# A change to a kernel

A Trainium2 kernel in Tile for eight cores. Each change is traced through the code before it is run; then its result is given, and at the end why.

## The inputs

From the reference program:

~~~python
D_MODEL = 1024
BATCH = 1
SEQ = 256
DEPTH = 2
N_MIXERS = 2
N_RG_LAYERS = (DEPTH + 1) // 2
N_AT_LAYERS = DEPTH // 2
NORM_EPS = 1e-6
LRU_WIDTH = D_MODEL
LRU_N_BLOCKS = 4
LRU_BLOCK_W = LRU_WIDTH // LRU_N_BLOCKS
CONV_WIDTH = 4
LRU_C = 8.0
A_MIN, A_MAX = 0.9, 0.999
ATT_WIDTH = D_MODEL
N_HEADS = 8
HEAD_DIM = ATT_WIDTH // N_HEADS
ROT_DIM = HEAD_DIM // 4
ROPE_THETA = 500000.0
MOBA_BLOCK = 256
MOBA_TOPK = 3
Q_CHUNK = 16
kernel_name = "hybrid_rglru_moba_gated"
_drawn_inputs = setup_float32
def setup_float32(seed: int = 0) -> dict:
    key = jax.random.key(0)
    ks = jax.random.split(key, 20)
    na, nb = N_RG_LAYERS, N_AT_LAYERS
    f32 = jnp.float32
    def nrm(k, shape, fan_in):
        return jax.random.normal(k, shape, f32) * (fan_in ** -0.5)
    a_c = jax.random.uniform(ks[9], (na, LRU_WIDTH), f32, A_MIN, A_MAX)
    a0 = a_c ** (1.0 / LRU_C)
    lam = jnp.log(a0) - jnp.log1p(-a0)
    return {
        "x": jax.random.normal(ks[0], (BATCH, SEQ, D_MODEL), f32),
        "rg_norm": 1.0 + 0.02 * jax.random.normal(ks[1], (na, D_MODEL), f32),
        "rg_w_in": nrm(ks[2], (na, D_MODEL, 2 * LRU_WIDTH), D_MODEL),
        "rg_conv_w": nrm(ks[3], (na, CONV_WIDTH, LRU_WIDTH), CONV_WIDTH),
        "rg_conv_b": 0.01 * jax.random.normal(ks[4], (na, LRU_WIDTH), f32),
        "rg_w_rgate": nrm(ks[5], (na, LRU_N_BLOCKS, LRU_BLOCK_W, LRU_BLOCK_W), LRU_BLOCK_W),
        "rg_b_rgate": 0.01 * jax.random.normal(ks[6], (na, LRU_N_BLOCKS, LRU_BLOCK_W), f32),
        "rg_w_igate": nrm(ks[7], (na, LRU_N_BLOCKS, LRU_BLOCK_W, LRU_BLOCK_W), LRU_BLOCK_W),
        "rg_b_igate": 0.01 * jax.random.normal(ks[8], (na, LRU_N_BLOCKS, LRU_BLOCK_W), f32),
        "rg_lambda": lam,
        "rg_w_out": nrm(ks[10], (na, LRU_WIDTH, D_MODEL), LRU_WIDTH),
        "at_norm": 1.0 + 0.02 * jax.random.normal(ks[11], (nb, D_MODEL), f32),
        "at_w_in": nrm(ks[12], (nb, D_MODEL, 4 * ATT_WIDTH), D_MODEL),
        "at_w_out": nrm(ks[13], (nb, ATT_WIDTH, D_MODEL), ATT_WIDTH),
        "final_norm": 1.0 + 0.02 * jax.random.normal(ks[14], (D_MODEL,), f32),
    }
def setup_float32(seed=0):
    import zlib
    import numpy as np
    out = dict(_drawn_inputs(seed))
    spreads = {}
    factors = {'rg_norm': 6.063,
     'rg_b_rgate': 8.0,
     'rg_b_igate': 8.0,
     'at_norm': 8.0,
     'final_norm': 2.879}
    for name, (base, spread) in spreads.items():
        noise = np.random.default_rng([zlib.crc32(name.encode()), seed]).standard_normal(out[name].shape)
        drawn = base * np.exp(spread * noise) if base else spread * noise
        out[name] = __import__('jax').numpy.asarray(drawn.astype(out[name].dtype))
    for name, factor in factors.items():
        out[name] = (out[name] * factor).astype(out[name].dtype)
    return out
def setup_inputs():
    return {k: jnp.asarray(v).astype(jnp.bfloat16) for k, v in setup_float32(0).items()}
~~~

## The kernel

This version passes the check below.

~~~python
import contextlib
import math
import numpy as np
import concourse.bass as bass
from concourse import mybir
AF = mybir.ActivationFunctionType
OP = mybir.AluOpType
AX = mybir.AxisListType
BF = mybir.dt.bfloat16
F32 = mybir.dt.float32
HF = mybir.dt.float16
ALL8 = ("core_a", "core_b", "hbm")
PAIR = ("core_a", "core_b")
def input_shard_spec():
    return {
        "rg_conv_w": (None, None, PAIR),
        "rg_conv_b": (None, PAIR),
        "rg_w_rgate": (None, PAIR, None, "hbm"),
        "rg_b_rgate": (None, PAIR, "hbm"),
        "rg_w_igate": (None, PAIR, None, "hbm"),
        "rg_b_igate": (None, PAIR, "hbm"),
        "rg_lambda": (None, ALL8),
        "rg_w_out": (None, None, ALL8),
        "at_norm": (None, ALL8),
        "at_w_out": (None, None, ALL8),
        "final_norm": (ALL8,),
    }
def rope_tables():
    pos = np.arange(256, dtype=np.float32)
    inv = np.float32(500000.0) ** (-np.arange(0, 32, 2, dtype=np.float32) / np.float32(32))
    ang = (pos[:, None] * inv[None, :]).astype(np.float32)
    c, s = np.cos(ang).T, np.sin(ang).T
    t = np.zeros((32, 512), np.float16)
    t[0:16, 0:256] = c
    t[16:32, 0:256] = c
    t[0:16, 256:512] = s
    t[16:32, 256:512] = s
    return t
def kernel(tc, ins, outs):
    nc = tc.nc
    out = outs[0]
    x = ins["x"]
    EPS = 1e-6
    ET = mybir.EngineType
    V, S, G, T = nc.vector, nc.scalar, nc.gpsimd, nc.tensor
    rope_d = nc.inline_tensor(rope_tables(), name="rope_tab")
    NLE = "natural_log_exp_and_others"
    EXPS = "exp_and_others"
    with (
        tc.sbuf_pool(name="sb", bufs=1) as sb,
        tc.psum_pool(name="ps", bufs=1) as pp,
        tc.manual_schedule(engines={ET.PE, ET.Activation, ET.DVE, ET.SP, ET.Pool}),
    ):
        def st(shape, dt, name):
            return sb.tile(shape, dt, name=name)
        def pt(shape, dt, name, bank):
            return pp.tile(shape, dt, name=name, tag=f"bank{bank}")
        zw = st([128, 512], BF, "zw")
        V.memset(zw[:], 0.0)
        win = ins["rg_w_in"][0].rearrange("(p k) c -> p k c", k=8)
        wa_src = ins["at_w_in"][0].rearrange("(k p) c -> p k c", p=128)
        xr = [st([128, 1024], BF, f"xr{t}") for t in range(2)]
        nc.sync.dma_start(out=xr[0][:], in_=x[0, 0:128])
        S.dma_start(out=xr[1][:], in_=x[0, 128:256])
        S.preload_act_table_set(NLE)
        lamc, brow, gatc = st([128, 1], BF, "lamc"), st([1, 256], BF, "brow"), st([128, 1], BF, "gatc")
        S.dma_start(out=lamc[:], in_=ins["rg_lambda"][0].unsqueeze(1))
        S.dma_start(out=brow[:, 0:128], in_=ins["rg_b_rgate"][0])
        S.dma_start(out=brow[:, 128:256], in_=ins["rg_b_igate"][0])
        onesb = st([128, 128], BF, "onesb")
        G.memset(onesb[:], 1.0)
        ident = st([128, 128], BF, "ident")
        G.affine_select(ident[:], onesb[:], pattern=[[-1, 128]], compare_op=OP.is_equal, fill=0.0, base=0, channel_multiplier=1)
        prmA = st([5, 256], BF, "prmA")
        gx = st([128, 8], BF, "gx")
        G.dma_start(out=gx[:], in_=ins["rg_norm"][0].rearrange("(p k) -> p k", k=8))
        G.dma_start(out=prmA[0:4, :], in_=ins["rg_conv_w"][0])
        G.dma_start(out=prmA[4:5, :], in_=ins["rg_conv_b"][:, :])
        def pair(shape, dt, name):
            return [st(shape, dt, f"{name}{t}") for t in range(2)]
        y = [st([128, 64], HF, f"y{i}") for i in range(4)]
        ye = pair([128, 8, 128], HF, "ye")
        x1g = [st([128, 64], HF, f"x1g{i}") for i in range(4)]
        x1e = pair([128, 8, 128], HF, "x1e")
        s1, s1e = st([128, 2], F32, "s1"), st([128, 8, 2], F32, "s1e")
        og, oe = pair([128, 128], HF, "og"), pair([128, 8, 128], HF, "oe")
        fin, fine = [pair([128, 64], BF, f"fin{t}") for t in range(2)], pair([128, 8, 128], BF, "fine")
        s3, s3e = pair([128, 2], F32, "s3"), pair([128, 8, 2], F32, "s3e")
        gfin = st([128, 128], BF, "gfin")
        shared = [b[:] for b in (*ye, *x1e, s1e, *oe, *fine, *s3e)]
        coll = contextlib.ExitStack()
        cc = coll.enter_context(tc.collective(replica_groups=[list(range(8))], shared_outs=shared, sems=15))
        onesf = st([128, 128], F32, "onesf")
        G.memset(onesf[:], 1.0)
        identf = st([128, 128], F32, "identf")
        G.affine_select(identf[:], onesf[:], pattern=[[-1, 128]], compare_op=OP.is_equal, fill=0.0, base=0, channel_multiplier=1)
        epst = st([128, 1], F32, "epst")
        G.memset(epst[:], EPS)
        xb = st([128, 2, 259], HF, "xb")
        G.memset(xb[:, :, 0:3], 0.0)
        pid = nc.sync.partition_id()
        wxb = [st([128, 4, 256], BF, f"wxb{h}") for h in range(2)]
        for h in range(2):
            nc.sync.dma_start(out=wxb[h][:], in_=win[:, 4 * h:4 * h + 4, bass.ds((pid // 2) * 256, 256)])
        wg = st([128, 8, 128], BF, "wg")
        nc.sync.dma_start(out=wg[:], in_=win[:, :, bass.ds(pid * 128 + 1024, 128)])
        wri = st([128, 2, 256], BF, "wri")
        nc.sync.dma_start(out=wri[:, :, 0:128], in_=ins["rg_w_rgate"][0, 0].rearrange("(j p) e -> p j e", p=128))
        nc.sync.dma_start(out=wri[:, :, 128:256], in_=ins["rg_w_igate"][0, 0].rearrange("(j p) e -> p j e", p=128))
        wo1 = st([128, 8, 128], BF, "wo1")
        nc.sync.dma_start(out=wo1[:], in_=ins["rg_w_out"][0].rearrange("(k p) d -> p k d", p=128))
        xc = st([128, 2, 128], BF, "xc")
        nc.sync.dma_start(out=xc[:], in_=x[0].rearrange("(t p) d -> p t d", p=128)[:, :, bass.ds(pid * 128, 128)])
        nc.sync.dma_start(out=gatc[:], in_=ins["at_norm"][0].unsqueeze(1))
        wa = [st([128, 8, 128], BF, f"wa{j}") for j in range(4)]
        wo2 = st([128, 8, 128], BF, "wo2")
        for j in (1, 0):
            nc.sync.dma_start(out=wa[j][:], in_=wa_src[:, :, bass.ds(pid * 128 + 1024 * j, 128)])
        ropet = st([32, 512], HF, "rope")
        nc.sync.dma_start(out=ropet[:], in_=rope_d[:, :])
        nc.sync.dma_start(out=wa[3][:], in_=wa_src[:, :, bass.ds(pid * 128 + 1024 * 3, 128)])
        def warm(n, w=None, bank=7):
            dps = pt([128, 512], F32, "warm", bank)
            for _ in range(n):
                T.matmul(dps[:], zw[:, 0:128] if w is None else w, zw[:], start=True, stop=True)
        warm(5)
        xT = st([128, 8, 256], HF, "xT")
        ssq = st([128, 2], F32, "ssq")
        scr = [st([128, 1024], BF, f"scr{t}") for t in range(2)]
        xps = [pt([128, 2, 256], BF, f"xTp{b}", (4, 0, 1, 7)[b]) for b in range(4)]
        def xslot(k):
            return xps[k // 2][:, k % 2, :]
        for k in range(8):
            T.transpose(xslot(k)[:, 0:128], xr[0][:, k::8], ident[:])
        gxf = st([128, 8], F32, "gxf")
        V.scalar_tensor_tensor(scr[0][:], xr[0][:], 1.0, xr[0][:], OP.mult, OP.mult, accum_out=ssq[:, 0:1])
        V.tensor_copy(gxf[:], gx[:])
        for k in range(8):
            T.transpose(xslot(k)[:, 128:256], xr[1][:, k::8], ident[:])
        S.activation(scr[1][:], xr[1][:], AF.Square, accum_out=ssq[:, 1:2])
        lnms = st([128, 2], F32, "lnms")
        rst1 = st([128, 2], F32, "rst1")
        S.activation(lnms[:], ssq[:], AF.Ln, bias=epst[:], scale=1.0 / 1024)
        pps = pt([128, 16], BF, "prmp", 6)
        T.transpose(pps[:, 0:5], prmA[:, 0:128], ident[0:5, 0:5])
        T.transpose(pps[:, 6:11], prmA[:, 128:256], ident[0:5, 0:5])
        prm = st([128, 2, 6], F32, "prm")
        r1hl = st([128, 2, 2], BF, "r1hl")
        def xcopy(k):
            if k < 6:
                V.tensor_scalar(xT[:, k, :], xslot(k), gxf[:, k:k + 1], None, OP.mult)
            else:
                S.activation(xT[:, k, :], xslot(k), AF.Copy, scale=gxf[:, k:k + 1])
        for k in range(3):
            xcopy(k)
        V.tensor_copy(prm[:, 0, 0:5], pps[:, 0:5])
        V.tensor_copy(prm[:, 1, 0:5], pps[:, 6:11])
        S.activation(rst1[:], lnms[:], AF.Exp, scale=-0.5)
        S.activation(r1hl[:, 0, :], lnms[:], AF.Exp, scale=-0.5)
        xcopy(6)
        xcopy(7)
        xcopy(3)
        V.tensor_tensor(r1hl[:, 1, :], rst1[:], r1hl[:, 0, :], OP.subtract)
        xcopy(4)
        xcopy(5)
        lamf, gatf_ = st([128, 1], F32, "lamf"), st([128, 1], F32, "gatf")
        V.tensor_copy(lamf[:], lamc[:])
        lam = lamf[:]
        l4 = st([128, 4], F32, "l4")
        V.tensor_scalar(l4[:, 0:1], lam, -1.0, None, OP.mult)
        V.tensor_tensor(l4[:, 0:1], l4[:, 0:1], lam, OP.min)
        dgc = st([128, 2, 4, 128], HF, "dgc")
        for j in range(2):
            for tap in range(4):
                G.affine_select(dgc[:, j, tap, :], prm[:, j, tap:tap + 1].broadcast_to([128, 128]), pattern=[[-1, 128]], compare_op=OP.is_equal, fill=0.0, base=0, channel_multiplier=1)
        rbp = pt([128, 256], F32, "rB1p", 5)
        rB1 = st([128, 256], F32, "rB1")
        xbp = [pt([128, 256], F32, f"xbp{j}", 2 + j) for j in range(2)]
        def in_mm(k, start=False, stop=False, js=(0, 1)):
            for j in js:
                T.matmul(xbp[j][:], wxb[k // 4][:, k % 4, j * 128:(j + 1) * 128], xT[:, k, :], start=start, stop=stop)
        for k in (0, 1, 2, 3):
            in_mm(k, start=(k == 0))
        for t in range(2):
            for h in range(2):
                T.matmul(rbp[:, t * 128:(t + 1) * 128], r1hl[:, h, t:t + 1].broadcast_to([128, 128]), ident[:], start=(h == 0), stop=(h == 1))
        S.activation(rB1[:], rbp[:], AF.Copy)
        for j in range(2):
            for k in (6, 4, 7, 5):
                in_mm(k, stop=(k == 5), js=(j,))
        gps = pt([128, 256], F32, "gps", 6)
        def g_mm(k):
            T.matmul(gps[:], wg[:, k, :], xT[:, k, :], start=(k == 0), stop=(k == 7))
        gp = [pt([128, 256], F32, f"gate{gi}", (4, 7)[gi]) for gi in range(2)]
        for gi in range(2):
            T.matmul(gp[gi][:], brow[0:1, gi * 128:(gi + 1) * 128], onesb[0:1, :].unsqueeze(1).broadcast_to([1, 2, 128]), start=True, stop=False)
        S.activation(l4[:, 1:2], l4[:, 0:1], AF.Exp)
        S.activation(l4[:, 2:3], l4[:, 1:2], AF.Ln, bias=1.0)
        S.preload_act_table_set(EXPS)
        for j in range(2):
            V.tensor_tensor(xb[:, j, 3:259], xbp[j][:], rB1[:], OP.mult)
        cl = st([128, 2], F32, "cl")
        V.scalar_tensor_tensor(l4[:, 3:4], lam, 0.0, l4[:, 2:3], OP.min, OP.subtract)
        V.tensor_scalar(cl[:, 0:1], l4[:, 3:4], 4.0, None, OP.mult)
        cvp = [pt([128, 256], F32, f"cvp{j}", j) for j in range(2)]
        xcv = st([128, 2, 256], HF, "xcv")
        for j in range(2):
            for tap in range(4):
                T.matmul(cvp[j][:], dgc[:, j, tap, :], xb[:, j, tap:tap + 256], start=(tap == 0), stop=(tap == 3))
        V.tensor_scalar(xcv[:, 0, :], cvp[0][:], prm[:, 0, 4:5], None, OP.add)
        V.tensor_scalar(xcv[:, 1, :], cvp[1][:], prm[:, 1, 4:5], None, OP.add)
        hv = V.partition_id() % 2
        mask = st([128, 128], BF, "mask")
        zeros = st([128, 128], F32, "zeros")
        G.memset(zeros[:], 0.0)
        G.affine_select(mask[:], zeros[:], pattern=[[-1, 128]], compare_op=OP.is_ge, fill=-1e30, base=0, channel_multiplier=1)
        mask2 = st([128, 256], BF, "mask2")
        G.memset(mask2[:, 0:128], 0.0)
        G.affine_select(mask2[:, 128:256], zeros[:], pattern=[[1, 128]], compare_op=OP.is_ge, fill=-1e30, base=0, channel_multiplier=-1)
        rotm = st([128, 128], HF, "rotm")
        G.memset(rotm[:], 0.0)
        G.memset(zeros[0:32, 0:16], -1.0)
        G.affine_select(rotm[0:32, 0:16], zeros[0:32, 0:16], pattern=[[-1, 16]], compare_op=OP.is_equal, fill=0.0, base=-16, channel_multiplier=1)
        G.affine_select(rotm[0:32, 16:32], onesf[0:32, 0:16], pattern=[[-1, 16]], compare_op=OP.is_equal, fill=0.0, base=0, channel_multiplier=1)
        sA, snk1, snq1 = st([128, 2, 128], HF, "sA"), st([128, 128], HF, "snk1"), st([128, 128], HF, "snq1")
        for b in (sA, snk1, snq1):
            G.memset(b[:], 0.0)
        def gate_mm(gi, j):
            T.matmul(gp[gi][:], wri[:, j, gi * 128:(gi + 1) * 128], xcv[:, j, :], start=False, stop=(j == 1))
        for k in (0, 1, 2):
            g_mm(k)
        gate_mm(0, 0)
        gate_mm(1, 0)
        g_mm(3)
        gate_mm(0, 1)
        gate_mm(1, 1)
        for k in (4, 5, 6, 7):
            g_mm(k)
        tr = st([128, 256], F32, "tr")
        S.activation(tr[:], gp[0][:], AF.Tanh, scale=0.5)
        ti = st([128, 256], F32, "ti")
        S.activation(ti[:], gp[1][:], AF.Tanh, scale=0.5)
        a = st([128, 256], F32, "a")
        S.activation(a[:], tr[:], AF.Exp, bias=cl[:, 0:1], scale=cl[:, 0:1])
        gs = st([128, 256], F32, "gs")
        V.scalar_tensor_tensor(gs[:], gps[:], 0.25, rB1[:], OP.mult, OP.mult)
        tg = st([128, 256], F32, "tg")
        S.activation(tg[:], gs[:], AF.Tanh, scale=2.0)
        S.preload_act_table_set("sqrt_and_others")
        V.tensor_scalar(a[:], a[:], 1.0, None, OP.min)
        a2 = st([128, 256], F32, "a2")
        V.tensor_tensor(a2[:], a[:], a[:], OP.mult)
        mu = st([128, 256], F32, "mu")
        for c in (slice(0, 128), slice(128, 256)):
            S.activation(mu[:, c], a2[:, c], AF.Sqrt, bias=1.0, scale=-1.0)
        S.preload_act_table_set(NLE)
        xi = st([128, 256], F32, "xi")
        V.scalar_tensor_tensor(xi[:], ti[:], 1.0, xcv[:, bass.ds(hv, 1), :].rearrange("p o s -> p (o s)"), OP.add, OP.mult)
        sg = st([128, 256], F32, "sg")
        V.scalar_tensor_tensor(sg[:], tg[:], 1.0, gs[:], OP.add, OP.mult)
        fB = st([128, 256], F32, "fB")
        V.tensor_scalar(fB[:], rB1[:], 1.0, None, OP.min)
        fr, f2n = st([128, 2], F32, "fr"), st([128, 2], F32, "f2n")
        V.tensor_scalar(fr[:], rst1[:], 1.0, None, OP.min)
        V.scalar_tensor_tensor(f2n[:], fr[:], 1.0 / 1024, fr[:], OP.mult, OP.mult)
        V.tensor_copy(gatf_[:], gatc[:])
        gatf = gatf_[:]
        u = st([128, 256], F32, "u")
        V.tensor_tensor(u[:, 0:128], xi[:, 0:128], mu[:, 0:128], OP.mult)
        G.tensor_tensor(u[:, 128:256], xi[:, 128:256], mu[:, 128:256], OP.mult)
        nsem = [0]
        def xchg(dst, src):
            i = nsem[0]
            nsem[0] += 1
            inc = cc.remote_dma_broadcast_einops(dst, src[:], remote_sem=cc.sems[i], repeat="R p f -> S p R f")
            cc.wait_inc(cc.sems[i], inc, acquire=[dst])
        hs = st([128, 256], F32, "hscan")
        def scan(i):
            c = slice(i * 128, (i + 1) * 128)
            V.tensor_tensor_scan(hs[:, c], a[:, c], u[:, c], hs[:, 127:128] if i else 0.0, OP.mult, OP.add)
        def gate_y(i):
            c = slice(i * 64, (i + 1) * 64)
            V.tensor_tensor(y[i][:], hs[:, c], sg[:, c], OP.mult)
            xchg(ye[i // 2][:, :, (i % 2) * 64:(i % 2) * 64 + 64], y[i])
        scan(0)
        gate_y(0)
        gate_y(1)
        scan(1)
        gate_y(2)
        gate_y(3)
        x1p = [pt([128, 64], F32, f"x1p{i}", (0, 1, 3, 5)[i]) for i in range(4)]
        for i in range(4):
            T.matmul(x1p[i][:], xc[:, i // 2, :], ident[:, (i % 2) * 64:(i % 2) * 64 + 64], start=True, stop=False)
        warm(14)
        sq = pair([128, 128], BF, "sq")
        sqp = pt([128, 2], F32, "sqp", 6)
        for i in range(4):
            for r in range(8):
                T.matmul(x1p[i][:], wo1[:, r, :], ye[i // 2][:, r, (i % 2) * 64:(i % 2) * 64 + 64], start=False, stop=(r == 7))
            V.scalar_tensor_tensor(x1g[i][:], x1p[i][:], gatf, fB[:, i * 64:i * 64 + 64], OP.mult, OP.mult)
            S.activation(sq[i // 2][:, (i % 2) * 64:(i % 2) * 64 + 64], x1p[i][:], AF.Square)
            xchg(x1e[i // 2][:, :, (i % 2) * 64:(i % 2) * 64 + 64], x1g[i])
        kq0 = pt([128, 2, 128], F32, "kq0", 1)
        k1p, q1p = pt([128, 128], F32, "k1p", 3), pt([128, 128], F32, "q1p", 4)
        def proj(dst, w, i):
            for r in range(8):
                T.matmul(dst, wa[w][:, r, :], x1e[i // 2][:, r, (i % 2) * 64:(i % 2) * 64 + 64], start=(r == 0), stop=(r == 7))
        proj(kq0[:, 1, 0:64], 1, 0)
        for t in range(2):
            T.matmul(sqp[:, t:t + 1], sq[t][:], onesb[:, 0:1], start=True, stop=True)
        proj(kq0[:, 0, 0:64], 0, 0)
        V.scalar_tensor_tensor(s1[:], sqp[:], 128.0 * EPS, f2n[:], OP.add, OP.mult)
        xchg(s1e[:], s1)
        V.memset(wa[2][:, 0, 0:1], 0.0)
        nc.sync.dma_start(out=wa[2][:], in_=wa_src[:, :, bass.ds(pid * 128 + 1024 * 2, 128)])
        V.memset(wo2[:, 0, 0:1], 0.0)
        nc.sync.dma_start(out=wo2[:], in_=ins["at_w_out"][0].rearrange("(k p) d -> p k d", p=128))
        nc.sync.dma_start(out=gfin[:], in_=ins["final_norm"][:].unsqueeze(0).broadcast_to([128, 128]))
        kqs0 = st([128, 2, 128], HF, "kqs0")
        k1s, q1s = st([128, 128], HF, "k1s"), st([128, 128], HF, "q1s")
        kqn = st([128, 4, 128], HF, "kqn")
        rp0 = pt([128, 2, 128], F32, "rp0", 5)
        rpk1, rpq1 = pt([128, 128], F32, "rpk1", 2), pt([128, 128], F32, "rpq1", 3)
        g2p = [pt([128, 128], F32, f"g2p{t}", t) for t in range(2)]
        rb2p = [pt([128, 128], F32, f"rB2p{t}", (6, 7)[t]) for t in range(2)]
        ssq2, ln2, rst2f = (st([128, 2], F32, n) for n in ("ssq2", "ln2", "rst2f"))
        rB2 = pair([128, 128], F32, "rB2")
        rhl = st([128, 2, 2], BF, "rhl")
        vp = [None, None]
        gs2, e2, sg2 = (pair([128, 128], F32, n) for n in ("gs2", "e2", "sg2"))
        vs = st([128, 2, 128], HF, "vs")
        C4 = 128.0 ** -0.25
        def g2_mm(t, r0, r1):
            for r in range(r0, r1):
                T.matmul(g2p[t][:], wa[3][:, r, :], x1e[t][:, r, :], start=(r == 0), stop=(r == 7))
        def v_mm(t, r0=0, r1=8):
            if r0 == 0:
                vp[t] = pt([128, 128], F32, f"vp{t}", (6, 3)[t])
            for r in range(r0, r1):
                T.matmul(vp[t][:], x1e[t][:, r, :], wa[2][:, r, :], start=(r == 0), stop=(r == 7))
        def v_out(t):
            S.activation(vs[:, t, :], vp[t][:], AF.Copy, scale=rst2f[:, t:t + 1])
        def rope(part, kq, sn, t, n):
            c, d = slice(t * 128, (t + 1) * 128), slice(256 + t * 128, 256 + (t + 1) * 128)
            cos, sin = ropet[:, c], ropet[:, d]
            if n == 2:
                cos, sin = (a_.unsqueeze(1).broadcast_to([32, 2, 128]) for a_ in (cos, sin))
            V.tensor_tensor((sn if part else kq)[0:32], kq[0:32], sin if part else cos, OP.mult)
        def rope_mm(dst, kq, sn):
            T.matmul(dst[:], ident[:], kq[:], start=True, stop=False)
            T.matmul(dst[:], rotm[:], sn[:], start=False, stop=True)
        def gate_in(t):
            V.tensor_tensor(gs2[t][:], g2p[t][:], rB2[t][:], OP.mult)
        def gate_e(t, n):
            if n == 0:
                S.activation(e2[t][:], gs2[t][:], AF.Exp, scale=-1.0)
            elif n == 1:
                S.activation(e2[t][:], e2[t][:], AF.Ln, bias=1.0)
            else:
                S.activation(e2[t][:], e2[t][:], AF.Exp, scale=-1.0)
        def gate_out(t):
            V.tensor_tensor(sg2[t][:], gs2[t][:], e2[t][:], OP.mult)
        nm = pair([128, 1], HF, "nm")
        scp = [pt([128, 128 * (t + 1)], F32, f"sc{t}", (5, 4)[t]) for t in range(2)]
        stp = [pt([128, t + 1, 128], F32, f"st{t}", (7, 2)[t]) for t in range(2)]
        pT = [st([128, t + 1, 128], HF, f"pT{t}") for t in range(2)]
        rsp, op_ = [None, None], [None, None]
        def score_mm(t):
            n = 128 * (t + 1)
            q = kqn[:, 3 * t, :]
            T.matmul(scp[t][:], q, kqn[:, 1:2 + t, :], start=True, stop=False)
            T.matmul(scp[t][:, n - 128:n], ident[:], mask[:], start=False, stop=True)
        def scoreT_mm(t):
            n = 128 * (t + 1)
            q = kqn[:, 3 * t, :]
            T.matmul(stp[t][:], ident[:], mask2[:, 256 - n:256], start=True, stop=False)
            for b in range(t + 1):
                T.matmul(stp[t][:, b, :], kqn[:, 1 + b, :], q, start=False, stop=False)
        def row_max(t):
            V.tensor_reduce(nm[t][:], scp[t][:], AX.X, OP.max, negate=True)
        def max_mm(t):
            i_ = ident[:].unsqueeze(1).broadcast_to([128, t + 1, 128])
            T.matmul(stp[t][:], nm[t][:].broadcast_to([128, 128]), i_, start=False, stop=True)
        def prob_exp(t):
            S.activation(pT[t][:], stp[t][:], AF.Exp)
        rs_col = [None, None]
        rsi = pair([128, 1], BF, "rsi")
        def rs_mm(t):
            rs_col[t] = pt([128, 1], F32, f"rsc{t}", t)
            for b in range(t + 1):
                T.matmul(rs_col[t][:], pT[t][:, b, :], onesb[:, 0:1], start=(b == 0), stop=(b == t))
            with nc.allow_low_precision(reason="reciprocal rounded once to bf16"):
                V.reciprocal(rsi[t][:], rs_col[t][:])
        def rb_mm(t):
            rsp[t] = pt([128, 128], F32, f"rsp{t}", t)
            T.matmul(rsp[t][:], rsi[t][:].broadcast_to([128, 128]), ident[:], start=True, stop=True)
        def pv_mm(t):
            op_[t] = pt([128, 128], F32, f"op{t}", (5, 4)[t])
            for b in range(t + 1):
                T.matmul(op_[t][:], vs[:, b, :], pT[t][:, b, :], start=(b == 0), stop=(b == t))
        def gate_norm(t):
            V.tensor_tensor(sg2[t][:], sg2[t][:], rsp[t][:], OP.mult)
        def og_out(t):
            V.tensor_tensor(og[t][:], op_[t][:], sg2[t][:], OP.mult)
            xchg(oe[t][:], og[t])
        proj(kq0[:, 1, 64:128], 1, 1)
        proj(kq0[:, 0, 64:128], 0, 1)
        S.activation(kqs0[:], kq0[:], AF.Copy)
        for i in (2, 3):
            proj(k1p[:, (i % 2) * 64:(i % 2) * 64 + 64], 1, i)
            proj(q1p[:, (i % 2) * 64:(i % 2) * 64 + 64], 0, i)
        V.tensor_reduce(ssq2[:], s1e[:].rearrange("p r t -> p t r"), AX.X, OP.add)
        S.activation(ln2[:], ssq2[:], AF.Ln)
        S.activation(rst2f[:], ln2[:], AF.Exp, scale=-0.5)
        S.activation(rhl[:, 0, :], ln2[:], AF.Exp, scale=-0.5)
        S.activation(k1s[:], k1p[:], AF.Copy)
        S.activation(q1s[:], q1p[:], AF.Copy)
        rope(1, kqs0, sA, 0, 2)
        rope(0, kqs0, sA, 0, 2)
        V.tensor_tensor(rhl[:, 1, :], rst2f[:], rhl[:, 0, :], OP.subtract)
        rope(1, k1s, snk1, 1, 1)
        rope(1, q1s, snq1, 1, 1)
        rope(0, k1s, snk1, 1, 1)
        rope(0, q1s, snq1, 1, 1)
        def rb2_mm(h):
            for t in range(2):
                T.matmul(rb2p[t][:], rhl[:, h, t:t + 1].broadcast_to([128, 128]), ident[:], start=(h == 0), stop=(h == 1))
        g2_mm(0, 0, 2)
        rb2_mm(0)
        rb2_mm(1)
        for t in range(2):
            S.activation(rB2[t][:], rb2p[t][:], AF.Copy)
        rope_mm(rp0, kqs0, sA)
        g2_mm(0, 2, 5)
        rope_mm(rpk1, k1s, snk1)
        rope_mm(rpq1, q1s, snq1)
        g2_mm(0, 5, 8)
        g2_mm(1, 0, 2)
        V.scalar_tensor_tensor(kqn[:, 0:2, :], rp0[:], C4, rB2[0][:].unsqueeze(1).broadcast_to([128, 2, 128]), OP.mult, OP.mult)
        V.scalar_tensor_tensor(kqn[:, 2, :], rpk1[:], C4, rB2[1][:], OP.mult, OP.mult)
        V.scalar_tensor_tensor(kqn[:, 3, :], rpq1[:], C4, rB2[1][:], OP.mult, OP.mult)
        score_mm(0)
        scoreT_mm(0)
        gate_in(0)
        row_max(0)
        gate_e(0, 0)
        g2_mm(1, 2, 4)
        score_mm(1)
        row_max(1)
        gate_e(0, 1)
        g2_mm(1, 4, 8)
        gate_in(1)
        max_mm(0)
        prob_exp(0)
        gate_e(0, 2)
        gate_out(0)
        gate_e(1, 0)
        scoreT_mm(1)
        v_mm(0, 0, 2)
        max_mm(1)
        prob_exp(1)
        v_mm(0, 2, 5)
        rs_mm(0)
        v_mm(0, 5, 8)
        V.tensor_scalar(vs[:, 0, :], vp[0][:], rst2f[:, 0:1], None, OP.mult)
        v_mm(1, 0, 3)
        rb_mm(0)
        gate_norm(0)
        v_mm(1, 3, 4)
        rs_mm(1)
        gate_e(1, 1)
        v_mm(1, 4, 7)
        pv_mm(0)
        v_mm(1, 7, 8)
        gate_e(1, 2)
        gate_out(1)
        og_out(0)
        v_out(1)
        rb_mm(1)
        gate_norm(1)
        pv_mm(1)
        og_out(1)
        ssq3, l3, r3 = (pair([128, 1], F32, n) for n in ("ssq3", "l3", "r3"))
        def sum3(t):
            if t == 0:
                V.tensor_reduce(ssq3[t][:], s3e[t][:].rearrange("p r o -> p (r o)"), AX.X, OP.add)
                return
            S.activation(scr[1][:, 0:16], s3e[t][:].rearrange("p r o -> p (r o)"), AF.Copy, accum_out=ssq3[t][:])
        x2p = [[pt([128, 64], F32, f"x2p{t}{h}", ((6, 2), (7, 3))[t][h]) for h in range(2)] for t in range(2)]
        for t in range(2):
            for h in range(2):
                c = slice(h * 64, h * 64 + 64)
                T.matmul(x2p[t][h][:], ident[:], xc[:, t, c], start=True, stop=False)
                for r in range(8):
                    T.matmul(x2p[t][h][:], ye[t][:, r, :], wo1[:, r, c], start=False, stop=False)
        for t in range(2):
            for h in range(2):
                c = slice(h * 64, h * 64 + 64)
                for r in range(8):
                    T.matmul(x2p[t][h][:], oe[t][:, r, :], wo2[:, r, c], start=False, stop=(r == 7))
                S.activation(scr[0][:, c], x2p[t][h][:], AF.Square, accum_out=s3[t][:, h:h + 1])
            xchg(s3e[t][:], s3[t])
            i, inc = nsem[0], 0
            nsem[0] += 1
            for h in range(2):
                c = slice(h * 64, h * 64 + 64)
                V.tensor_tensor(fin[t][h][:], x2p[t][h][:], gfin[:, c], OP.mult)
                if t == 1 and h == 0:
                    sum3(0)
                inc += cc.remote_dma_broadcast_einops(fine[t][:, :, c], fin[t][h][:], remote_sem=cc.sems[i], repeat="R p f -> S p R f")
            cc.wait_inc(cc.sems[i], inc, acquire=[fine[t][:]])
        coll.close()
        o = pair([128, 8, 128], BF, "o")
        def out_part(t, r, n, eng):
            V.tensor_scalar(o[t][:, r:r + n, :], fine[t][:, r:r + n, :], r3[t][:], None, OP.mult)
            eng.dma_start(out=out[0, t * 128:(t + 1) * 128, r * 128:(r + n) * 128], in_=o[t][:, r:r + n, :].rearrange("p r d -> p (r d)"))
        def rstd3(t):
            S.activation(l3[t][:], ssq3[t][:], AF.Ln, bias=epst[:], scale=1.0 / 1024)
            S.activation(r3[t][:], l3[t][:], AF.Exp, scale=-0.5)
        rstd3(0)
        sum3(1)
        rstd3(1)
        out_part(0, 0, 4, nc.sync)
        out_part(0, 4, 4, nc.sync)
        out_part(1, 0, 4, nc.sync)
        out_part(1, 4, 4, nc.sync)
~~~

## The check

Each version is built for the chip and then run in the instruction-level simulator with its race detector on. The run must end, and the outputs must be finite and agree with the reference within bounds. A version can fail by a data race, a semaphore race, a deadlock, NaN or inf, wrong values, a read of memory that it has not written, or a refusal by the build. The simulator fills memory that was never written with NaN and refuses most reads of bytes that still belong to an earlier tile. Tile gives a tile its slot at its first write; tiles of one tag take their slots in the order in which the code first writes them, while other ready work may be reordered; a deadlock over slots is found when the kernel is built.

## Change 1, to the kernel above

~~~diff
--- before.py
+++ after.py
@@ -210,13 +210,13 @@
         V.tensor_scalar(xcv[:, 0, :], cvp[0][:], prm[:, 0, 4:5], None, OP.add)
         V.tensor_scalar(xcv[:, 1, :], cvp[1][:], prm[:, 1, 4:5], None, OP.add)
         hv = V.partition_id() % 2
-        mask = st([128, 128], BF, "mask")
         zeros = st([128, 128], F32, "zeros")
         G.memset(zeros[:], 0.0)
-        G.affine_select(mask[:], zeros[:], pattern=[[-1, 128]], compare_op=OP.is_ge, fill=-1e30, base=0, channel_multiplier=1)
+        mask = st([128, 128], BF, "mask")
         mask2 = st([128, 256], BF, "mask2")
         G.memset(mask2[:, 0:128], 0.0)
-        G.affine_select(mask2[:, 128:256], zeros[:], pattern=[[1, 128]], compare_op=OP.is_ge, fill=-1e30, base=0, channel_multiplier=-1)
+        G.affine_select(mask[:], zeros[:], pattern=[[1, 128]], compare_op=OP.is_ge, fill=-1e30, base=0, channel_multiplier=-1)
+        G.affine_select(mask2[:, 128:256], zeros[:], pattern=[[-1, 128]], compare_op=OP.is_ge, fill=-1e30, base=0, channel_multiplier=1)
         rotm = st([128, 128], HF, "rotm")
         G.memset(rotm[:], 0.0)
         G.memset(zeros[0:32, 0:16], -1.0)
@@ -361,23 +361,21 @@
         def gate_out(t):
             V.tensor_tensor(sg2[t][:], gs2[t][:], e2[t][:], OP.mult)
         nm = pair([128, 1], HF, "nm")
+        msc = [st([128, 128 * (t + 1)], F32, f"msc{t}") for t in range(2)]
         scp = [pt([128, 128 * (t + 1)], F32, f"sc{t}", (5, 4)[t]) for t in range(2)]
         stp = [pt([128, t + 1, 128], F32, f"st{t}", (7, 2)[t]) for t in range(2)]
         pT = [st([128, t + 1, 128], HF, f"pT{t}") for t in range(2)]
         rsp, op_ = [None, None], [None, None]
         def score_mm(t):
-            n = 128 * (t + 1)
             q = kqn[:, 3 * t, :]
-            T.matmul(scp[t][:], q, kqn[:, 1:2 + t, :], start=True, stop=False)
-            T.matmul(scp[t][:, n - 128:n], ident[:], mask[:], start=False, stop=True)
+            T.matmul(scp[t][:], q, kqn[:, 1:2 + t, :], start=True, stop=True)
         def scoreT_mm(t):
-            n = 128 * (t + 1)
             q = kqn[:, 3 * t, :]
-            T.matmul(stp[t][:], ident[:], mask2[:, 256 - n:256], start=True, stop=False)
+            T.matmul(stp[t][:, t, :], ident[:], mask[:], start=True, stop=False)
             for b in range(t + 1):
                 T.matmul(stp[t][:, b, :], kqn[:, 1 + b, :], q, start=False, stop=False)
         def row_max(t):
-            V.tensor_reduce(nm[t][:], scp[t][:], AX.X, OP.max, negate=True)
+            V.tensor_tensor_reduce(msc[t][:], scp[t][:], mask2[:, 128 - 128 * t:256], -1.0, 3e38, OP.add, OP.min, nm[t][:])
         def max_mm(t):
             i_ = ident[:].unsqueeze(1).broadcast_to([128, t + 1, 128])
             T.matmul(stp[t][:], nm[t][:].broadcast_to([128, 128]), i_, start=False, stop=True)
@@ -473,8 +471,8 @@
         pv_mm(0)
         v_mm(1, 7, 8)
         gate_e(1, 2)
+        og_out(0)
         gate_out(1)
-        og_out(0)
         v_out(1)
         rb_mm(1)
         gate_norm(1)
~~~

### Trace

1. The diff, hunk by hunk.
 - Hunk A: `zeros` and its memset come before `mask` is allocated. The two `affine_select` patterns are exchanged between `mask` and `mask2[:, 128:256]`.
 - Hunk B: new SBUF tiles `msc0` [128,128] F32 and `msc1` [128,256] F32.
 - Hunk B: `score_mm` loses its mask matmul and closes its group with `stop=True` (banks 5 and 4).
 - Hunk B: `scoreT_mm` starts its group on block t only, with `mask` (banks 7 and 2).
 - Hunk B: `row_max` becomes one `V.tensor_tensor_reduce` over `scp[t]` and `mask2`, writing `msc[t]` and `nm[t]`.
 - Hunk C: `og_out(0)` moves ahead of `gate_out(1)`.

2. Hunk A, contents. `mask` is now selected with `pattern=[[1, 128]]`, `channel_multiplier=-1`: the condition is f - p >= 0. Zero stays where f >= p, and -1e30 goes elsewhere. With partition = key and free = query this is the causal mask for transposed scores. `mask2[:, 128:256]` has p - f >= 0, which keeps query partition p >= key f, the causal mask for untransposed scores. `mask2[:, 0:128]` is still zero. The names exchange roles, so every use must exchange too; steps 4 and 7 check this.

3. Hunk A, order on GpSimd. `G.memset(zeros[:], 0.0)` precedes both selects, and `G.memset(zeros[0:32, 0:16], -1.0)` still follows both. Could a select see the -1 corner? Each is a reader of `zeros` recorded before the overwrite, so Tile's WAR tracking orders the overwrite after both. Both masks are fully written before any use: `mask` 128 columns, `mask2` 0:128 and 128:256. No other line reads either mask outside the edited functions.

4. `row_max` shapes and values. The slice is `mask2[:, 128 - 128 * t:256]`. For t=0 it is 128:256, width 128, against `scp[0]` [128,128] and `msc0` [128,128]. For t=1 it is 0:256, width 256, against `scp[1]` [128,256] and `msc1` [128,256]. Keys 0..127 get zero for queries 128..255, and keys 128..255 get the triangle. Both are right for rows holding the queries of tile t, as `score_mm` uses q as the stationary operand and keys as moving.
 With the arguments read as scale -1.0, initial value 3e38, op0 add, op1 min, the stream is -(score + mask) and its minimum is -max(score + mask). This equals the earlier `OP.max, negate=True` up to rounding. Masked entries become +1e30 and never win, since the diagonal is always allowed. 3e38 fits fp32 and the stream goes to F32, so nothing becomes inf. The final value has score size and fits the fp16 `nm`.
 The Trainium skill does not spell out this instruction's argument order; the given positions form a consistent negative maximum.

5. Operand legality of that instruction. `scp[t]` is in PSUM and `mask2` is in SBUF, so there is one PSUM tensor input; the skill's PSUM page allows a VectorE instruction at most one. There is only one SBUF tensor input, so the two-quadrant hang condition does not apply. Everything starts at partition 0. `msc` is in SBUF, so no narrow PSUM write occurs. `nm` in fp16 holds a minimum, which selects one element and adds nothing, unlike a low-precision sum. No printed builder line shows a refusal of an fp16 minimum; the earlier max also wrote fp16.

6. `score_mm`. For t=0, `T.matmul(scp[0][:], q, kqn[:, 1:2, :], start=True, stop=True)` writes all 128 columns. For t=1, `kqn[:, 1:3, :]` gives 256 columns. Every element read by `row_max` is written, and TensorE completion is awaited by Tile's RAW tracking. Bank 5 passes `rp0` -> `sc0` -> `op0`, and bank 4 `q1p` -> `sc1` -> `op1`. The reader of `sc0` remains `row_max(0)`, issued before `pv_mm(0)` first writes `op0`; removing a matmul drops no wait that another access needs.

7. `scoreT_mm`, t=0. `stp[0][:, 0, :]` is the whole tile, started with `mask`. The product of `ident` and `mask` is `mask[m, n]`, with m = key and n = query, the orientation from step 2. Then b=0 adds keys times queries, and `max_mm(0)` adds `nm` down the columns with `stop=True`. The sum is the old one.

8. `scoreT_mm`, t=1. The start matmul writes only `stp[1][:, 1, :]`, columns 128..255 of bank 2. Then b=0 writes block 0 with `start=False`. Does this accumulate onto stale data left in bank 2 by `rpk1`? The skill's PSUM page gives the zero region of a `first_mm` matmul: the whole 2 KiB bank times the written quadrants. The start has 128 output rows, so all four quadrants are cleared. `stp[1]` is 1024 bytes per partition in one bank. Block 0's bits are therefore clear, and b=0 overwrites there and sets them. b=1 finds block 1's bits set and adds to the mask. `max_mm(1)` then finds all 256 columns set and adds.
 TensorE matmuls complete in program order, so mask, b=0, b=1 and max land in that order. Could another group start in bank 2 between them? `scoreT_mm(1)`, `v_mm(0, 0, 2)`, `max_mm(1)` is the sequence, and `vp[0]` sits in bank 6. `rpk1` was finished earlier in that bank, and the next tile, `x2p01`, is written far later. The simulator follows written-bits, so this overwrite is neither a stale add nor a read of unfilled memory.

9. Value effect in block 0. Formerly zero mask + scores, now scores only: identical. `prob_exp(1)` reads all 256 columns, and every one is written. The single `msc` write per t has no reader, so no dependency arises from it.

10. `nm` timing. `max_mm(t)` broadcasts `nm[t]` as the stationary operand. `nm[t]` is written by `tensor_tensor_reduce` as its last argument, in program order before `max_mm(t)`. Tile orders the pair if the accumulator operand is tracked as an output, as it is for other `accum_out` uses here (`ssq`, `s3`). The new instruction is somewhat longer on VectorE, which costs time only.

11. Space. `msc` adds 512 + 1024 = 1536 bytes per partition; the large tiles (weights, exchange buffers, `xr`, `scr`, `xT`) are some tens of KiB against about 208 KiB, so this growth is small.

12. Hunk C. VectorE now issues `og_out(0)` before `gate_out(1)`. `og_out(0)` needs `op_[0]` from `pv_mm(0)` and `sg2[0]` from `gate_norm(0)`. `pv_mm(0)` needs `vs[:, 0, :]` and `pT[0]`; the first comes from a VectorE line far above and the second from ScalarE. Could PE be blocked on `gate_out(1)`? Its first dependent is `gate_norm(1)`, which follows on VectorE itself. `v_mm(1, 7, 8)` writes bank 3 and needs only weights and `x1e[1]`. ScalarE's `gate_e(1, 2)` needs no new VectorE result. No cycle appears.

13. Semaphores. `og_out(0)` still takes the exchange number before `og_out(1)`, and `sum3` and the `s3` exchanges come later. Each exchange keeps its own `cc.sems[i]`: 4 `y` + 4 `x1g` + 1 `s1` + 2 `og` + 2 `s3` + 2 `fin` = 15, equal to `sems=15`. `sg2[1]` is written after `og_out(0)` but is a separate tile from `sg2[0]`.

14. Weighing. No certain fault emerges. The riskiest new access is the b=0 matmul on `stp[1][:, 0, :]` with `start=False`, closed by the preceding `T.matmul(stp[t][:, t, :], ident[:], mask[:], start=True, stop=False)`, which clears the bits across the bank. The remaining doubt is the builder's acceptance of the new reduce with an fp16 accumulator. The forecast is a pass.

Verdict before the run: it passes the check (chance of passing: 75 in 100).

### Result

The version passed the check.

## Why change 1 passed

A near version produced NaN or inf:

~~~text
concourse.bass_interp.WorkerFailure: Worker process crashed during simulation: 1 (exit code 1), 2 (exit code 1), 3 (exit code 1), 4 (exit code 1), 5 (exit code 1), 6 (exit code 1), 7 (exit code 1), 8 (exit code 1)
Worker 1 raised bass_rust.NonfiniteError: dt.float32@st0_523_set:[[128, 128], [1, 128]]_acted has 42 nonfinite elements, 0.25634765625%
(The other workers' errors are in this exception's `raised`, and on stderr.)
~~~

From that version to this one:

~~~diff
--- before.py
+++ after.py
@@ -213,6 +213,8 @@
         zeros = st([128, 128], F32, "zeros")
         G.memset(zeros[:], 0.0)
+        mask = st([128, 128], BF, "mask")
         mask2 = st([128, 256], BF, "mask2")
         G.memset(mask2[:, 0:128], 0.0)
+        G.affine_select(mask[:], zeros[:], pattern=[[1, 128]], compare_op=OP.is_ge, fill=-1e30, base=0, channel_multiplier=-1)
         G.affine_select(mask2[:, 128:256], zeros[:], pattern=[[-1, 128]], compare_op=OP.is_ge, fill=-1e30, base=0, channel_multiplier=1)
         rotm = st([128, 128], HF, "rotm")
@@ -370,6 +372,7 @@
         def scoreT_mm(t):
             q = kqn[:, 3 * t, :]
+            T.matmul(stp[t][:, t, :], ident[:], mask[:], start=True, stop=False)
             for b in range(t + 1):
-                T.matmul(stp[t][:, b, :], kqn[:, 1 + b, :], q, start=(b == 0), stop=False)
+                T.matmul(stp[t][:, b, :], kqn[:, 1 + b, :], q, start=False, stop=False)
         def row_max(t):
             V.tensor_tensor_reduce(msc[t][:], scp[t][:], mask2[:, 128 - 128 * t:256], -1.0, 3e38, OP.add, OP.min, nm[t][:])
@@ -379,5 +382,4 @@
         def prob_exp(t):
             S.activation(pT[t][:], stp[t][:], AF.Exp)
-            G.affine_select(pT[t][:, t, :], pT[t][:, t, :], pattern=[[1, 128]], compare_op=OP.is_ge, fill=0.0, base=0, channel_multiplier=-1)
         rs_col = [None, None]
         rsi = pair([128, 1], BF, "rsi")
~~~

The easiest place to break is the exponential. `row_max` takes the maximum over permitted keys only, because `mask2` puts -1e30 on the future ones. `max_mm` then subtracts each query's maximum from that query's whole column, so a future key may score far above it. `T.matmul(stp[t][:, t, :], ident[:], mask[:], start=True, stop=False)` adds -1e30 to those entries before `prob_exp` reads `stp[t]`, so their exponential falls to zero. The exchanged patterns make `mask` zero where query f >= key p, the orientation `stp` needs.

The near version lacks that matmul and writes zeros into `pT` with `G.affine_select(... fill=0.0 ...)` after the Exp. Its message reports 42 nonfinite elements of `st0` (128 x 128 = 16384, 0.256%) "acted", so the Exp had already overflowed. The message names no positions, but a permitted score lies at or below the subtracted maximum, up to rounding, so only future-key entries can overflow. The later select could not help.

The diff also moves the group start. In both versions one start clears the written-bits of the whole bank in all four quadrants (PSUM page), so for t=1 the block not written by the start is overwritten first and then accumulated. That is sound in either order and is not the near version's fault.

On a chip. No chip run of this version is shown, and a pass in the simulator leaves that open.

The trace in hindsight. The forecast was right. Steps 2 and 7 decided it: they fix the exchanged orientation and show that the mask still enters the sum before the Exp. The trace gave the b=0 matmul that relies on the bank-clearing start as the riskiest access; step 8 closes it correctly, but the near version's failure comes from the mask missing before the Exp, and no step says that an unmasked future score could overflow the Exp. The 15 exchanges in step 13 recount as 4+4+1+2+2+2. The pass settles, for the build and simulator, the doubt in steps 4, 5 and 14 about the argument order and fp16 output of `tensor_tensor_reduce`, and in step 10 its tracking of `nm`.

To carry over. When a causal mask is moved or its two orientations are exchanged, check that it still enters the scores before the Exp, in that tile's key and query order, if the subtracted maximum covers permitted keys only; zeroing afterwards is too late.
